# A change to a kernel

A Trainium2 kernel in Tile. Each change is traced through the code before it is run; then its result is given, and at the end why.

## The inputs

From the reference program:

~~~python
D_MODEL = 1024
BATCH = 1
SEQ = 256
DEPTH = 1
ATTN_HEADS = 8
ATTN_HEAD_DIM = 64
ATTN_WIDTH = ATTN_HEADS * ATTN_HEAD_DIM
MOBA_BLOCK = 256
MOBA_TOPK = 3
Q_BLOCK = 128
MLSTM_HEADS = 4
MLSTM_HEAD_DIM = 128
MLSTM_WIDTH = MLSTM_HEADS * MLSTM_HEAD_DIM
MLSTM_CHUNK = 128
CONV_K = 4
SPLIT_SIZES = (ATTN_WIDTH, ATTN_WIDTH, ATTN_WIDTH,
               MLSTM_WIDTH, MLSTM_WIDTH, MLSTM_WIDTH, MLSTM_WIDTH,
               MLSTM_HEADS, MLSTM_HEADS,
               D_MODEL, D_MODEL)
IN_WIDTH = sum(SPLIT_SIZES)
N_GROUPS = 4
EXPERTS_PER_GROUP = 8
N_EXPERTS = N_GROUPS * EXPERTS_PER_GROUP
TOPK_IN_GROUP = 2
EXPERT_FF = 512
ROW_BLOCK = 256
PLE_DIM = 256
EPS = 1e-6
kernel_name = "hybrid_moba_mlstm_hmoe_block"
~~~

The reference program's inputs, by name, type and shape:

~~~text
x: float32 [1, 256, 1024]
p: float32 [1, 1, 256, 256]
mix_norm_g: float32 [1, 1024]
w_in: float32 [1, 1024, 5640]
b_gate: float32 [1, 2048]
conv_w: float32 [1, 4, 1024]
conv_b: float32 [1, 1024]
mlstm_if_b: float32 [1, 8]
mlstm_norm_g: float32 [1, 512]
w_up_attn: float32 [1, 512, 1024]
w_up_mlstm: float32 [1, 512, 1024]
w_out: float32 [1, 1024, 1024]
ffn_norm_g: float32 [1, 1024]
router_group_w: float32 [1, 1024, 4]
router_group_b: float32 [1, 4]
router_expert_w: float32 [1, 1024, 32]
router_expert_b: float32 [1, 32]
expert_w_gate: float32 [1, 32, 1024, 512]
expert_w_up: float32 [1, 32, 1024, 512]
expert_w_down: float32 [1, 32, 512, 1024]
ple_norm_g: float32 [1, 1024]
w_ple_gate: float32 [1, 1024, 1024]
w_ple_proj: float32 [1, 256, 1024]
final_norm_g: float32 [1024]
~~~

## The kernel

This version passes the check below. Parts that the changes do not touch are left out, as marked.

~~~python
from contextlib import ExitStack
import concourse.bass as bass
import concourse.tile as tile
from concourse import mybir
from concourse.bass import ds
from concourse._compat import with_exitstack
F32 = mybir.dt.float32
F32R = mybir.dt.float32r
BF16 = mybir.dt.bfloat16
I32 = mybir.dt.int32
U32 = mybir.dt.uint32
AF = mybir.ActivationFunctionType
OP = mybir.AluOpType
AX = mybir.AxisListType
PSUM = bass.MemoryType.PSUM
P = 128
T = 256
NB = 2
D = 1024
KD = 8
HA, DA = 8, 64
HM, DM = 4, 128
NE, NG, EG = 32, 4, 8
FF = 512
EPS = 1e-6
CAP = 32
QUAD = 4
NQ = NE // QUAD
ESTR = 256
NITEM = 16
NEG = -1.0e30
NRING = 10
LOOP_AT = 3
IN_OFF = dict(aq=0, ak=512, av=1024, mq=1536, mk=2048, mv=2560, mo=3072, mi=3584, mf=3588,
              ga=3592, gm=4616)
@with_exitstack
def layer(ctx: ExitStack, tc: tile.TileContext, A, dbg=None):
    nc = tc.nc
    mm = nc.tensor.matmul
    const = ctx.enter_context(tc.tile_pool(name="const", bufs=1))
    keep = ctx.enter_context(tc.tile_pool(name="keep", bufs=1))
    ring = ctx.enter_context(tc.tile_pool(name="ring", bufs=NRING))
    small = ctx.enter_context(tc.tile_pool(name="small", bufs=2))
    front = ExitStack()
    fc = front.enter_context(tc.tile_pool(name="fc", bufs=1))
    def slot(shape, dt=F32, name="wt"):
        return ring.tile(shape, dt, name=name, tag="ring")
    h = keep.tile([P, NB, D], F32, name="h")
    y = keep.tile([P, NB, D], F32, name="y")
    x_v = A["x"].rearrange("o (b p) d -> p (o b) d", p=P)
    g1r = fc.tile([KD, P], F32, name="g1r")
# ... lines 52 to 54 left out
    rows = fc.tile([76, P], F32, name="rows")
# ... lines 56 to 69 left out
    wif = fc.tile([P, KD, 8], F32, name="wif")
    w_in = A["w_in"].rearrange("o d n -> (o d) n")
    ifb = fc.tile([36, 1], F32, name="ifb")
    def load_if():
        nc.sync.dma_start(out=wif, in_=w_in[:, 3584:3592].rearrange("(k p) n -> p k n", p=P))
        ifb_v = A["mlstm_if_b"].rearrange("o n -> n o")
        nc.sync.dma_start(out=ifb[0:4], in_=ifb_v[0:4])
        nc.sync.dma_start(out=ifb[32:36], in_=ifb_v[4:8])
    wr = fc.tile([P, KD, 8 + NE], F32, name="wr")
    rb = fc.tile([P, 8 + NE], F32, name="rb")
    nc.gpsimd.memset(wr[:, :, NG:8], 0.0)
    nc.gpsimd.memset(rb[:, NG:8], -3.0e38)
    def load_router():
        nc.sync.dma_start(out=wr[:, :, 0:NG],
                            in_=A["router_group_w"].rearrange("o (k p) n -> p (o k) n", p=P))
        nc.sync.dma_start(out=wr[:, :, 8:],
                            in_=A["router_expert_w"].rearrange("o (k p) n -> p (o k) n", p=P))
        nc.sync.dma_start(out=rb[:, 0:NG], in_=A["router_group_b"].to_broadcast([P, NG]))
        nc.sync.dma_start(out=rb[:, 8:], in_=A["router_expert_b"].to_broadcast([P, NE]))
    def load_cols(src, c0, first=False):
        t = slot([P, KD, 512])
        v = src[:, c0:c0 + 512].rearrange("(k p) n -> p k n", p=P)
        if first:
            for f in range(4):
                nc.sync.dma_start(out=t[:, :, f * P:(f + 1) * P], in_=v[:, :, f * P:(f + 1) * P])
            return t
        for q in range(2):
            nc.sync.dma_start(out=t[:, 4 * q:4 * q + 4], in_=v[:, 4 * q:4 * q + 4])
        return t
    def load_rows(src, k0):
        t = slot([P, 4, D])
        v = src[k0 * P:(k0 + 4) * P].rearrange("(k p) n -> p k n", p=P)
        for q in range(2):
            nc.sync.dma_start(out=t[:, 2 * q:2 * q + 2], in_=v[:, 2 * q:2 * q + 2])
        return t
    ident = const.tile([P, P], F32, name="ident")
# ... lines 106 to 108 left out
    mhalf = const.tile([P, 8], F32, name="mhalf")
    nc.gpsimd.memset(mhalf, -0.5)
    XT = slot([P, 2, KD, T], F32R, name="XT")
    nc.gpsimd.memset(XT[:, 0, 0, 0:2].bitcast(F32), 0.0)
    x_hi, x_lo = XT[:, 0], XT[:, 1]
    RW = slot([P, 4096], F32, name="RW")
    raw = RW[:, 0:8 * (T + 3)].rearrange("p (f t) -> p f t", f=8)
    nc.gpsimd.memset(raw[:, :, 0:3], 0.0)
    QK = slot([P, 2, 8, T], F32, name="QK")
    nc.gpsimd.memset(QK[:, 0, 0, 0:1], 0.0)
    aqk, qkc = QK[:, 0], QK[:, 1]
    VV = slot([P, 4096], F32, name="VV")
    av = VV[:, 0:1024].rearrange("p (b n) -> p b n", b=NB)
# ... lines 122 to 130 left out
    YS = slot([P, 2, 2, 4, T], F32R, name="YS")
    nc.gpsimd.memset(YS[:, 0, 0, 0, 0:2].bitcast(F32), 0.0)
    ya_hi, ya_lo, ym_hi, ym_lo = YS[:, 0, 0], YS[:, 0, 1], YS[:, 1, 0], YS[:, 1, 1]
    GT = slot([P, 2, 8, T], F32, name="GT")
# ... lines 135 to 146 left out
    MT = slot([P, 2, KD, T], F32R, name="MT")
    nc.gpsimd.memset(MT[:, 0, 0, 0:2].bitcast(F32), 0.0)
    m_hi, m_lo = MT[:, 0], MT[:, 1]
    identb = const.tile([P, P], BF16, name="identb")
    nc.gpsimd.tensor_copy(out=identb, in_=ident)
    mneg = fc.tile([P, P], BF16, name="mneg")
# ... lines 153 to 155 left out
    mpos = fc.tile([P, P], BF16, name="mpos")
# ... lines 157 to 159 left out
    lower = const.tile([P, P], BF16, name="lower")
# ... lines 161 to 163 left out
    onesb = const.tile([P, P], BF16, name="onesb")
    nc.gpsimd.memset(onesb, 1.0)
    iota_e = const.tile([P, NE], F32, name="iota_e")
    nc.gpsimd.iota(iota_e, pattern=[[1, NE]], base=0, channel_multiplier=0,
                   allow_small_or_imprecise_dtypes=True)
    ones_e = const.tile([P, NE], F32, name="ones_e")
    nc.gpsimd.memset(ones_e, 1.0)
    slot_code = const.tile([P, QUAD, CAP], F32, name="slot_code")
    nc.gpsimd.iota(slot_code, pattern=[[ESTR, QUAD], [1, CAP]], base=0, channel_multiplier=0,
                   allow_small_or_imprecise_dtypes=True)
    ones4 = fc.tile([HM, T], F32, name="ones4")
    nc.gpsimd.memset(ones4, 1.0)
    def rstd_of(out, ss, n, width):
        nc.vector.tensor_scalar(out, ss, 1.0 / n, EPS, op0=OP.mult, op1=OP.add)
        nc.gpsimd.tensor_tensor(out, out, mhalf[:, 0:width], op=OP.pow)
    psf = front.enter_context(tc.tile_pool(name="psf", bufs=2, space=PSUM))
    stage = front.enter_context(tc.tile_pool(name="stage", bufs=3))
    wk = front.enter_context(tc.tile_pool(name="wk", bufs=2))
    def split(dst_hi, dst_lo, src, scale=None):
        if scale is None:
            ins = nc.scalar.activation(dst_hi, src, AF.Copy)
            nc.vector.tensor_tensor(dst_lo, src, dst_hi.bitcast(F32), op=OP.subtract)
        else:
            ins = nc.scalar.activation(dst_hi, src, AF.Copy, scale=scale)
            nc.vector.scalar_tensor_tensor(dst_lo, src, scale, dst_hi.bitcast(F32),
                                           op0=OP.mult, op1=OP.subtract)
        return ins
    pg1 = psf.tile([P, 512], F32, name="pg1", tag="tp")
    nc.tensor.transpose(pg1[:, 0:KD], g1r, ident[0:KD, 0:KD])
    g1c = fc.tile([P, KD], F32, name="g1c")
    nc.vector.tensor_copy(out=g1c, in_=pg1[:, 0:KD])
    cols = const.tile([P, 76], F32, name="cols")
    bgh = fc.tile([P, 16], F32, name="bgh")
    def col(nm, i):
        return cols[:, col_of[nm] + i:col_of[nm] + i + 1]
    def load_columns():
        pcol = psf.tile([P, 512], F32, name="pcol", tag="tp")
        nc.tensor.transpose(pcol[:, 0:76], rows, ident[0:76, 0:76])
        nc.vector.tensor_copy(out=cols, in_=pcol[:, 0:76])
        nc.vector.tensor_scalar(bgh, cols[:, col_of["bg"]:col_of["bg"] + 16], 0.5, None, op0=OP.mult)
    for k in range(0, KD, 2):
        pt = psf.tile([P, 2, T], F32, name="pt", tag="tp")
        for kk in range(2):
            for b in range(NB):
                nc.tensor.transpose(pt[:, kk, b * P:(b + 1) * P], h[:, b, (k + kk) * P:(k + kk + 1) * P], ident)
        for kk in range(2):
            last = split(x_hi[:, k + kk], x_lo[:, k + kk], pt[:, kk], scale=g1c[:, k + kk:k + kk + 1])
    ss = small.tile([P, 8], F32, name="ss")
    r1 = small.tile([P, 8], F32, name="r1", bufs=1)
    for b in range(NB):
        sq = nc.scalar.activation(y[:, b], h[:, b], AF.Square, accum_out=ss[:, b:b + 1])
        tc.add_manual_dep(sq.ins, last.ins.name, mybir.DependencyInfo(
# ... lines 216 to 219 left out
    prt = psf.tile([P, 512], F32, name="prt", tag="tp")
    for b in range(NB):
        nc.tensor.transpose(prt[:, b * P:(b + 1) * P], r1[:, b:b + 1].to_broadcast([P, P]), ident)
    rT = fc.tile([P, T], F32, name="rT")
    nc.vector.tensor_copy(out=rT, in_=prt[:, 0:T])
    def proj_T(wt, kn, nf, ahi, alo, out):
        for f in range(0, nf):
            for k4 in range(0, kn, 4):
                whi = stage.tile([P, 4, P], F32R, name="whi", tag="whi")
                wlo = stage.tile([P, 4, P], F32R, name="wlo", tag="wlo")
                split(whi, wlo, wt(k4, f))
                for kk in range(4):
                    k = k4 + kk
                    mm(out[:, f], whi[:, kk], ahi[:, k], start=(k == 0), stop=False)
                    mm(out[:, f], whi[:, kk], alo[:, k], start=False, stop=False)
                    mm(out[:, f], wlo[:, kk], ahi[:, k], start=False, stop=(k == kn - 1))
    def proj_N(wt, ahi, alo, outs):
        for k in range(KD):
            whi = stage.tile([P, 512], F32R, name="whi", tag="whi")
            wlo = stage.tile([P, 512], F32R, name="wlo", tag="wlo")
            split(whi, wlo, wt[:, k])
            for b in range(NB):
                bs = slice(b * P, (b + 1) * P)
                mm(outs[b], ahi[:, k, bs], whi, start=(k == 0), stop=False)
                mm(outs[b], ahi[:, k, bs], wlo, start=False, stop=False)
                mm(outs[b], alo[:, k, bs], whi, start=False, stop=(k == KD - 1))
    def chunk_T(wt, evac):
        for half in range(2):
            po = psf.tile([P, 2, T], F32, name="po", tag="po", bufs=3)
            proj_T(lambda k, f: wt[:, k:k + 4, half * 256 + f * P:half * 256 + f * P + P], KD, 2, x_hi, x_lo, po)
            evac(2 * half, po)
    rT2 = rT[:, None, :].to_broadcast([P, 2, T])
    for ci, nm in enumerate(("mq", "mk")):
        def evac(f, po, ci=ci):
            i0 = ci * 4 + f
            nc.vector.tensor_tensor(raw[:, i0:i0 + 2, 3:], po, rT2, op=OP.mult)
        chunk_T(wts[nm], evac)
    def conv(i):
        acc = wk.tile([P, T], F32, name="acc", tag="pr")
        nc.scalar.activation(acc, raw[:, i, 0:T], AF.Identity, scale=col("cw", i), bias=col("cb", i))
        for c in range(1, 4):
            nc.vector.scalar_tensor_tensor(acc, raw[:, i, c:c + T], col("cw", 8 * c + i), acc,
                                           op0=OP.mult, op1=OP.add)
        nc.scalar.activation(qkc[:, i], acc, AF.Tanh, scale=0.5)
        nc.vector.scalar_tensor_tensor(qkc[:, i], qkc[:, i], 1.0, acc, op0=OP.add, op1=OP.mult)
    def evac_q(f, po):
        nc.vector.tensor_tensor(aqk[:, f:f + 2], po, rT2, op=OP.mult)
    def evac_k(f, po):
        nc.vector.tensor_tensor(aqk[:, 4 + f:4 + f + 2], po, rT2, op=OP.mult)
    amc = fc.tile([P, NB, 2, HM], F32, name="amc")
    def if_gates():
# ... lines 271 to 274 left out
        pif = psf.tile([P, 2, T], F32, name="pif", tag="po", bufs=3)
# ... lines 276 to 285 left out
        nc.scalar.activation(t0, t0, AF.Exp, scale=-1.0)
        nc.scalar.activation(t0, t0, AF.Ln, bias=1.0)
# ... lines 288 to 293 left out
        pam = psf.tile([P, 512], F32, name="pam", tag="tp")
# ... lines 295 to 300 left out
    def token_proj(nm):
        outs = [psf.tile([P, 512], F32, name="po", tag="po", bufs=3) for _ in range(NB)]
        proj_N(wts[nm], x_hi, x_lo, outs)
        for b in range(NB):
            if nm == "av":
                nc.scalar.activation(av[:, b], outs[b], AF.Copy, scale=r1[:, b:b + 1])
            elif nm == "mv":
                nc.scalar.activation(mva[:, b, :, 0:DM], outs[b].rearrange("p (h d) -> p h d", h=HM), AF.Copy,
                                     scale=r1[:, b:b + 1])
            else:
                nc.scalar.activation(smo[:, b], outs[b], AF.Tanh, scale=r1[:, 2 + b:3 + b])
                nc.gpsimd.tensor_scalar(smo[:, b], smo[:, b], 1.0, 1.0, op0=OP.mult, op1=OP.add)
    def attention(hp):
        pyy = psf.tile([P, 512], F32, name="pyy", tag="at", bufs=3)
        for s in range(2):
            rs_ = slice(64 * s, 64 * s + 64)
            pa = psf.tile([P, 512], F32, name="pa", tag="at", bufs=3)
            for b in range(NB):
                c = slice(0, 128) if b == 0 else slice(128, 384)
                dg = slice(0, 128) if b == 0 else slice(256, 384)
                mm(pa[:, c], aqk[rs_, hp, b * P:(b + 1) * P], aqk[rs_, 4 + hp, 0:P * (b + 1)],
                   start=True, stop=False)
                mm(pa[:, dg], identb, mneg, start=False, stop=True)
            st = small.tile([P, 8], F32, name="st", tag="st")
            nc.vector.tensor_reduce(st[:, 0:1], pa[:, 0:128], axis=AX.X, op=OP.max)
            nc.vector.tensor_reduce(st[:, 1:2], pa[:, 128:384], axis=AX.X, op=OP.max)
            nc.vector.tensor_scalar(st[:, 0:2], st[:, 0:2], -(DA ** -0.5), None, op0=OP.mult)
            pr = wk.tile([P, 384], F32, name="pr", tag="pr")
            nc.scalar.activation(pr[:, 0:128], pa[:, 0:128], AF.Exp, bias=st[:, 0:1], scale=DA ** -0.5,
                                 accum_out=st[:, 2:3])
            nc.scalar.activation(pr[:, 128:384], pa[:, 128:384], AF.Exp, bias=st[:, 1:2], scale=DA ** -0.5,
                                 accum_out=st[:, 3:4])
            nc.vector.reciprocal(st[:, 4:6], st[:, 2:4])
            nc.vector.tensor_scalar(pr[:, 0:128], pr[:, 0:128], st[:, 4:5], None, op0=OP.mult)
            nc.vector.tensor_scalar(pr[:, 128:384], pr[:, 128:384], st[:, 5:6], None, op0=OP.mult)
            ptp = psf.tile([P, 512], F32, name="ptp", tag="tp")
            for j in range(3):
                nc.tensor.transpose(ptp[:, j * P:(j + 1) * P], pr[:, j * P:(j + 1) * P], ident)
            prT = wk.tile([P, 384], F32, name="prT", tag="prT")
            nc.vector.tensor_copy(out=prT, in_=ptp[:, 0:384])
            hd = 2 * hp + s
            mm(pyy[rs_, 0:T], av[:, 0, hd * DA:(hd + 1) * DA], prT[:, 0:T], start=True, stop=False,
               skip_group_check=True)
            mm(pyy[rs_, P:T], av[:, 1, hd * DA:(hd + 1) * DA], prT[:, T:384], start=False, stop=True,
               skip_group_check=True)
        split(ya_hi[:, hp], ya_lo[:, hp], pyy[:, 0:T])
    ssm = small.tile([P, NB, HM], F32, name="ssm")
    def mlstm(hd):
        pE = psf.tile([P, 512], F32, name="pE", tag="at", bufs=3)
        row = ident[0:HM, hd:hd + 1].to_broadcast([HM, P])
        mm(pE[:, 0:T], row, Mx, start=True, stop=False)
        mm(pE[:, 0:P], identb, mpos, start=False, stop=True)
        mm(pE[:, T:384], row, Mx[:, P:T], start=True, stop=False)
        mm(pE[:, T:384], identb, mpos, start=False, stop=True)
        E = wk.tile([P, 384], F32, name="E", tag="pr")
        nc.scalar.activation(E[:, 0:T], pE[:, 0:T], AF.Exp, bias=amc[:, 0, 0, hd:hd + 1], scale=-1.0)
        nc.scalar.activation(E[:, T:384], pE[:, T:384], AF.Exp, bias=amc[:, 1, 0, hd:hd + 1], scale=-1.0)
        pS = psf.tile([P, 512], F32, name="pS", tag="at", bufs=3)
        mm(pS[:, 0:T], qkc[:, 4 + hd, 0:P], qkc[:, hd], start=True, stop=True)
        mm(pS[:, T:384], qkc[:, 4 + hd, P:T], qkc[:, hd, P:T], start=True, stop=True)
        WT = wk.tile([P, 384], F32, name="WT", tag="prT")
        nc.vector.scalar_tensor_tensor(WT, pS[:, 0:384], 0.25 * DM ** -0.5, E, op0=OP.mult, op1=OP.mult)
        pN = psf.tile([P, NB, 256], F32, name="pN", tag="tp")
        mm(pN[:, 0, 0:DM + 1], WT[:, 0:P], mva[:, 0, hd, 0:DM + 1], start=True, stop=True)
        mm(pN[:, 1, 0:DM + 1], WT[:, P:T], mva[:, 0, hd, 0:DM + 1], start=True, stop=False)
        mm(pN[:, 1, 0:DM + 1], WT[:, T:384], mva[:, 1, hd, 0:DM + 1], start=False, stop=True)
        dn = small.tile([P, 2, NB], F32, name="dn", tag="dn")
        nc.vector.tensor_copy(out=dn[:, 0], in_=pN[:, :, DM])
        nc.vector.scalar_tensor_tensor(dn[:, 1], dn[:, 0], -1.0, dn[:, 0], op0=OP.mult, op1=OP.max)
        nc.vector.tensor_tensor(dn[:, 1], dn[:, 1], amc[:, :, 1, hd], op=OP.max)
        nc.vector.reciprocal(dn[:, 0], dn[:, 1])
        sl = slice(hd * DM, (hd + 1) * DM)
        for b in range(NB):
            nc.vector.scalar_tensor_tensor(smo[:, b, sl], pN[:, b, 0:DM], dn[:, 0, b:b + 1], smo[:, b, sl],
                                           op0=OP.mult, op1=OP.mult)
            sq = wk.tile([P, DM], F32, name="sq", tag="pr")
            nc.scalar.activation(sq, smo[:, b, sl], AF.Square, accum_out=ssm[:, b, hd:hd + 1])
    def mlstm_norm():
        rm = small.tile([P, NB, HM], F32, name="rm")
        rstd_of(rm.rearrange("p b h -> p (b h)"), ssm.rearrange("p b h -> p (b h)"), 4 * DM, 8)
        for hd in range(HM):
            for b in range(NB):
                sl = slice(hd * DM, (hd + 1) * DM)
                nc.vector.tensor_scalar(smo[:, b, sl], smo[:, b, sl], rm[:, b, hd:hd + 1], 0.5,
                                        op0=OP.mult, op1=OP.mult)
            pt = psf.tile([P, 512], F32, name="pt", tag="tp")
            for b in range(NB):
                nc.tensor.transpose(pt[:, b * P:(b + 1) * P], smo[:, b, hd * DM:(hd + 1) * DM], ident)
            split(ym_hi[:, hd], ym_lo[:, hd], pt[:, 0:T], scale=col("gml", hd))
    def gate_chunk(gi, c):
        def evac(f, po):
            i = c * 4 + f
            nc.vector.tensor_tensor(GT[:, gi, i:i + 2], po, rT2, op=OP.mult)
            for ff in range(2):
                nc.scalar.activation(GT[:, gi, i + ff], GT[:, gi, i + ff], AF.Tanh, scale=0.5,
                                     bias=bgh[:, gi * 8 + i + ff:gi * 8 + i + ff + 1])
        chunk_T(wts[("ga", "gm")[gi], c], evac)
# ... lines 398 to 422 left out
    for f in range(0, KD, 2):
        pA = psf.tile([P, 2, T], F32, name="po", tag="po", bufs=3)
        wt, c0 = wup[f // 4], (f % 4) * P
        proj_T(lambda k, ff: wt[:, 0, 0:4, c0 + ff * P:c0 + ff * P + P], 4, 2, ya_hi, ya_lo, pA)
        pM = psf.tile([P, 2, T], F32, name="po", tag="po", bufs=3)
        proj_T(lambda k, ff: wt[:, 1, 0:4, c0 + ff * P:c0 + ff * P + P], 4, 2, ym_hi, ym_lo, pM)
        mg = wk.tile([P, 2, T], F32, name="mg", tag="pr")
        mg2 = wk.tile([P, 2, T], F32, name="mg2", tag="prT")
# ... lines 431 to 434 left out
    ss2 = small.tile([P, NB, 2], F32, name="ss2", bufs=1)
    r2 = small.tile([P, NB], F32, name="r2", bufs=1)
    NL = 8 + NE
    plg = [psf.tile([P, 512], F32, name="plg", tag="at", bufs=3) for _ in range(NB)]
    for c in range(2):
        outs = [psf.tile([P, 512], F32, name="po", tag="po", bufs=3) for _ in range(NB)]
        proj_N(wout[c], m_hi, m_lo, outs)
        for b in range(NB):
            hs = h[:, b, c * 512:(c + 1) * 512]
            nc.vector.tensor_tensor(hs, outs[b], hs, op=OP.add)
            nc.scalar.activation(y[:, b, c * 512:(c + 1) * 512], hs, AF.Square, accum_out=ss2[:, b, c:c + 1])
        for k in range(4 * c, 4 * c + 4, 2):
            pt = psf.tile([P, 2, T], F32, name="pt", tag="tp")
# ... lines 448 to 450 left out
            hg = wk.tile([P, 2, T], F32, name="hg", tag="pr")
            for kk in range(2):
                nc.vector.tensor_scalar(hg[:, kk], pt[:, kk], col("g2", k + kk), None, op0=OP.mult)
            for kk in range(2):
                for b in range(NB):
                    mm(plg[b][:, 0:NL], hg[:, kk, b * P:(b + 1) * P], wr[:, k + kk],
                       start=(k + kk == 0), stop=(k + kk == KD - 1))
    nc.vector.tensor_tensor(r2, ss2[:, :, 0], ss2[:, :, 1], op=OP.add)
    rstd_of(r2, r2, D, NB)
    lg = keep.tile([P, NB, NL], F32, name="lg")
    gt = small.tile([P, NB, 8], F32, name="gt", bufs=1)
    gi_ = small.tile([P, NB, 8], U32, name="gi_", bufs=1)
    gf = small.tile([P, NB], F32, name="gf", bufs=1)
# ... lines 464 to 470 left out
    oh = small.tile([P, NB, NG], F32, name="oh", bufs=1)
    nc.vector.tensor_tensor(oh, iota_e[:, None, 0:NG].to_broadcast([P, NB, NG]),
                            gf[:, :, None].to_broadcast([P, NB, NG]), op=OP.is_equal)
    eg = small.tile([P, NB, NG, EG], F32, name="eg", bufs=1)
    nc.vector.tensor_tensor(eg, lg[:, :, 8:].rearrange("p b (g e) -> p b g e", g=NG),
                            oh[:, :, :, None].to_broadcast([P, NB, NG, EG]), op=OP.mult)
    es = small.tile([P, NB, EG], F32, name="es", bufs=1)
    nc.vector.tensor_reduce(es, eg.rearrange("p b g e -> p b e g"), axis=AX.X, op=OP.add)
    et = small.tile([P, NB, 8], F32, name="et", bufs=1)
    ei = small.tile([P, NB, 8], U32, name="ei", bufs=1)
# ... lines 481 to 484 left out
    ef = small.tile([P, 2, NB], F32, name="ef", bufs=1)
    nc.vector.tensor_copy(out=ef, in_=ei[:, :, 0:2].rearrange("p b k -> p k b"))
    eid = keep.tile([P, 2, NB], F32, name="eid")
    nc.vector.scalar_tensor_tensor(eid, gf[:, None, :].to_broadcast([P, 2, NB]), float(EG), ef,
                                   op0=OP.mult, op1=OP.add)
    sk = small.tile([P, 2 * NB, NE], F32, name="sk", bufs=1)
# ... lines 491 to 493 left out
    selb = keep.tile([P, NB, NE], BF16, name="selb")
    nc.vector.tensor_tensor(selb, sk[:, 0:NB], sk[:, NB:], op=OP.add)
    prk = psf.tile([P, 512], F32, name="prk", tag="tp")
# ... lines 497 to 499 left out
    pos = keep.tile([P, 2, NB], F32, name="pos")
# ... lines 501 to 505 left out
    wgt = keep.tile([P, 2, NB], F32, name="wgt")
    ng = small.tile([P, 2, NB], F32, name="ng", bufs=1)
    ge = small.tile([P, NG], F32, name="ge")
    gs = small.tile([P, 2, NB], F32, name="gs", bufs=1)
# ... lines 510 to 512 left out
    for b in range(NB):
        nc.scalar.activation(ge, lg[:, b, 0:NG], AF.Exp, bias=ng[:, 0, b:b + 1], accum_out=gs[:, 0, b:b + 1])
        nc.scalar.activation(wgt[:, 1, b:b + 1], et[:, b, 1:2], AF.Exp, bias=ng[:, 1, b:b + 1])
    nc.vector.scalar_tensor_tensor(gs[:, 0], wgt[:, 1], 1.0, gs[:, 0], op0=OP.add, op1=OP.mult)
    nc.vector.reciprocal(gs[:, 1], gs[:, 0])
    nc.vector.tensor_tensor(wgt, wgt, gs[:, None, 1].to_broadcast([P, 2, NB]), op=OP.mult)
    front.close()
    moe = ExitStack()
    psm = moe.enter_context(tc.tile_pool(name="psm", bufs=1, space=PSUM))
    mo = moe.enter_context(tc.tile_pool(name="mo", bufs=2))
# ... lines 523 to 525 left out
    def load_expert(e):
        gu = []
        for q in range(2):
            t = slot([P, 2, 4, 512])
            nc.sync.dma_start(out=t[:, 0], in_=wg_v[e][:, 4 * q:4 * q + 4])
            nc.sync.dma_start(out=t[:, 1], in_=wu_v[e][:, 4 * q:4 * q + 4])
            gu.append(t)
        dn = slot([P, 4, D])
        for q in range(2):
            nc.sync.dma_start(out=dn[:, 2 * q:2 * q + 2], in_=wd_v[e][:, 2 * q:2 * q + 2])
        return [gu[k // 4][:, :, k % 4] for k in range(KD)], [dn[:, j] for j in range(4)]
    g2k = cols[:, col_of["g2"]:col_of["g2"] + KD]
    def dispatch(off, code, n):
        po = mo.tile([P, 2, NB], F32, name="po_")
        nc.vector.tensor_scalar(po, pos, off, None, op0=OP.subtract)
        oneh = mo.tile([P, 2, NB, n], F32, name="oneh", tag="oneh", bufs=1)
        for k in range(2):
            for b in range(NB):
                nc.vector.tensor_scalar(oneh[:, k, b], code, po[:, k, b:b + 1], r2[:, b:b + 1],
                                        op0=OP.is_equal, op1=OP.mult)
        og = mo.tile([P, NB, n], F32, name="og", bufs=1)
        nc.vector.tensor_tensor(og, oneh[:, 0], oneh[:, 1], op=OP.add)
        xe = mo.tile([P, KD, n], F32, name="xe", bufs=1)
        for k4 in range(0, KD, 4):
            px = psm.tile([P, 4, n], F32, name="px", tag="px", bufs=1)
            for k in range(4):
                kc = (k4 + k) * P
                for b in range(NB):
                    mm(px[:, k], h[:, b, kc:kc + P], og[:, b], start=(b == 0), stop=(b == NB - 1))
            nc.vector.tensor_tensor(xe[:, k4:k4 + 4], px, g2k[:, k4:k4 + 4, None].to_broadcast([P, 4, n]),
                                    op=OP.mult)
        dw2 = mo.tile([P, 2, NB, n], F32, name="dw2", tag="oneh", bufs=1)
        for k in range(2):
            for b in range(NB):
                nc.vector.tensor_scalar(dw2[:, k, b], code, po[:, k, b:b + 1], wgt[:, k, b:b + 1],
                                        op0=OP.is_equal, op1=OP.mult)
        dw = mo.tile([P, NB, n], F32, name="dw", bufs=1)
        nc.vector.tensor_tensor(dw, dw2[:, 0], dw2[:, 1], op=OP.add)
        pt = psm.tile([P, NB, P], F32, name="pdw", tag="tp", bufs=2)
        for b in range(NB):
            nc.tensor.transpose(pt[0:n, b], dw[:, b], ident)
        dwT = mo.tile([P, NB, P], F32, name="dwT")
        nc.scalar.activation(dwT[0:n], pt[0:n], AF.Copy)
        return dwT, xe
    def expert(wts, xe, i, eo, row):
        gu, dn = wts
        pg = psm.tile([P, 2, P], F32, name="pg", tag="pg", bufs=2)
        for k in range(KD):
            for j in range(4):
                mm(pg[32 * j:32 * j + 32], xe[:, k, 32 * i:32 * i + 32], gu[k][:, :, j * P:(j + 1) * P],
                   start=(k == 0), stop=(k == KD - 1))
        sg = mo.tile([P, P], F32, name="sg")
        nc.scalar.activation(sg, pg[:, 0], AF.Silu)
        hid = mo.tile([P, P], F32, name="hid")
        nc.vector.tensor_tensor(hid, sg, pg[:, 1], op=OP.mult)
        pt = psm.tile([P, P], F32, name="pht", tag="tp", bufs=2)
        nc.tensor.transpose(pt, hid, ident)
        hT = mo.tile([P, P], F32, name="hT")
        nc.vector.tensor_copy(out=hT, in_=pt)
        pd = psm.tile([P, 256], F32, name="pd", tag="pd", bufs=1)
        for j in range(4):
            for c in range(4):
                mm(pd[32 * c:32 * c + 32], hT[:, 32 * j:32 * j + 32], dn[j][:, c * 256:(c + 1) * 256],
                   start=(j == 0), stop=(j == 3))
        for c in range(4):
            dst = eo[row:row + 32, c * 256:(c + 1) * 256]
            if c % 2:
                nc.vector.tensor_copy(out=dst, in_=pd[32 * c:32 * c + 32])
            else:
                nc.scalar.activation(dst, pd[32 * c:32 * c + 32], AF.Copy)
    def combine(dwT, eo, n, base):
        for b in range(NB):
            for c in range(2):
                ps = psm.tile([P, 512], F32, name="ps", tag="ps", bufs=2)
                mm(ps, dwT[0:n, b], eo[0:n, c * 512:(c + 1) * 512], start=True, stop=True)
                cs = slice(c * 512, (c + 1) * 512)
                nc.vector.tensor_tensor(y[:, b, cs], ps, base[:, b, cs], op=OP.add)
    code = slot_code.rearrange("p a b -> p (a b)")
    def overflow():
        prk = psm.tile([P, 512], F32, name="prk2", tag="tp", bufs=2)
        mm(prk[:, 0:NE], onesb, selb[:, 0], start=True, stop=False)
        mm(prk[:, 0:NE], onesb, selb[:, 1], start=False, stop=True)
        cnt = small.tile([P, NE], F32, name="cnt", bufs=1)
        nc.vector.tensor_copy(out=cnt, in_=prk[:, 0:NE])
        iota_i = small.tile([P, NITEM], F32, name="iota_i", bufs=1)
        nc.gpsimd.iota(iota_i, pattern=[[1, NITEM]], base=0, channel_multiplier=0,
                       allow_small_or_imprecise_dtypes=True)
        nblk = small.tile([P, NE], F32, name="nblk", bufs=1)
        nc.vector.tensor_scalar(nblk, cnt, float(CAP), None, op0=OP.is_gt)
        for i in range(2, T // CAP):
            nc.vector.scalar_tensor_tensor(nblk, cnt, float(CAP * i), nblk, op0=OP.is_gt, op1=OP.add)
        incl = small.tile([P, NE], F32, name="incl", bufs=1)
        nc.vector.tensor_tensor_scan(incl, ones_e, nblk, 0.0, op0=OP.mult, op1=OP.add)
        le = mo.tile([P, NITEM, NE], F32, name="le", tag="oneh", bufs=1)
        nc.vector.tensor_tensor(le, incl[:, None, :].to_broadcast([P, NITEM, NE]),
                                iota_i[:, :, None].to_broadcast([P, NITEM, NE]), op=OP.is_le)
        it_e = small.tile([P, NITEM], F32, name="it_e", bufs=1)
        nc.vector.tensor_reduce(it_e, le, axis=AX.X, op=OP.add)
        nc.vector.tensor_tensor(le, le, incl[:, None, :].to_broadcast([P, NITEM, NE]), op=OP.mult)
        it_b = small.tile([P, NITEM], F32, name="it_b", bufs=1)
        nc.vector.tensor_reduce(it_b, le, axis=AX.X, op=OP.max)
        nc.vector.tensor_tensor(it_b, iota_i, it_b, op=OP.subtract)
        nc.vector.tensor_scalar(it_b, it_b, float(CAP), float(CAP), op0=OP.mult, op1=OP.add)
        nc.vector.scalar_tensor_tensor(it_b, it_e, float(ESTR), it_b, op0=OP.mult, op1=OP.add)
        it_ei = small.tile([1, NITEM], I32, name="it_ei", bufs=1)
        nc.vector.tensor_scalar(it_ei, it_e[0:1], float(NE - 1), None, op0=OP.min)
        n_it = small.tile([1, 1], I32, name="n_it", bufs=1)
        nc.vector.tensor_copy(out=n_it, in_=incl[0:1, NE - 1:NE])
        n_rv = nc.values_load(n_it[0:1, 0:1], min_val=0, max_val=NITEM,
                              skip_runtime_bounds_check_because="number of blocks by construction")
        with tc.For_i(0, n_rv, 1):
            e_rv = nc.values_load(it_ei[0:1, 0:1], engines=[mybir.EngineType.SP], min_val=0, max_val=NE - 1,
                                  skip_runtime_bounds_check_because="clamped")
            gu, dn = [], []
            for k in range(KD):
                t = mo.tile([P, 2, 512], F32, name="ov", tag="ov")
                for a, src in enumerate((wg_v, wu_v)):
                    nc.sync.dma_start(out=t[:, a], in_=src[ds(e_rv, 1)].rearrange("e p k n -> p (e k) n")[:, k])
                gu.append(t)
            for j in range(4):
                t = mo.tile([P, D], F32, name="ov", tag="ov")
                nc.sync.dma_start(out=t, in_=wd_v[ds(e_rv, 1)].rearrange("e p k n -> p (e k) n")[:, j])
                dn.append(t)
            dwT, xe = dispatch(it_b[:, 0:1], code[:, 0:CAP], CAP)
            eo = mo.tile([P, D], F32, name="eo", bufs=1)
            expert((gu, dn), xe, 0, eo, 0)
            combine(dwT, eo, CAP, y)
            sh = small.tile([P, NITEM], F32, name="sh", bufs=1)
            nc.vector.tensor_copy(out=sh[:, 0:NITEM - 1], in_=it_b[:, 1:])
            nc.vector.tensor_copy(out=it_b[:, 0:NITEM - 1], in_=sh[:, 0:NITEM - 1])
            shi = small.tile([1, NITEM], I32, name="shi", bufs=1)
            nc.vector.tensor_copy(out=shi[:, 0:NITEM - 1], in_=it_ei[:, 1:])
            nc.vector.tensor_copy(out=it_ei[:, 0:NITEM - 1], in_=shi[:, 0:NITEM - 1])
    def embed():
        wpp = slot([P, 2, D], name="wpp")
        nc.sync.dma_start(out=wpp, in_=A["w_ple_proj"].rearrange("o (k p) n -> p (o k) n", p=P))
        ES = slot([P, 4096], name="ES")
        pin = ES[:, 0:512].rearrange("p (b n) -> p b n", b=NB)
        pT = ES[:, 512:1024].rearrange("p (k t) -> p k t", k=2)
        pe = ES[:, 1024:3072].rearrange("p (b n) -> p b n", b=NB)
        gfin = ES[:, 3072:4096]
        nc.sync.dma_start(out=pin, in_=A["p"].rearrange("l o (b p) d -> p (l o b) d", p=P))
        nc.sync.dma_start(out=gfin, in_=A["final_norm_g"].rearrange("(o d) -> o d", o=1).to_broadcast([P, D]))
        pp = psm.tile([P, 2, T], F32, name="pp", tag="tp", bufs=2)
        for k in range(2):
            for b in range(NB):
                nc.tensor.transpose(pp[:, k, b * P:(b + 1) * P], pin[:, b, k * P:(k + 1) * P], ident)
        nc.scalar.activation(pT, pp, AF.Copy)
        for b in range(NB):
            for c in range(2):
                ps = psm.tile([P, 512], F32, name="ps", tag="ps", bufs=2)
                for k in range(2):
                    mm(ps, pT[:, k, b * P:(b + 1) * P], wpp[:, k, c * 512:(c + 1) * 512],
                       start=(k == 0), stop=(k == 1))
                nc.scalar.activation(pe[:, b, c * 512:(c + 1) * 512], ps, AF.Copy, scale=0.5)
        return pe, gfin
    def gate_weights():
        wpg = A["w_ple_gate"].rearrange("o d n -> (o d) n")
        out = []
        for q in range(2):
            wt = load_rows(wpg, 4 * q)
            hi = slot([P, 4, D], F32R, name="ghi")
            lo = slot([P, 4, D], F32R, name="glo")
            for k in range(4):
                split(hi[:, k], lo[:, k], wt[:, k])
            out.append((hi, lo))
        return out
    for q in range(NQ):
        dwT, xe = dispatch(float(q * QUAD * ESTR), code, P)
        eo = mo.tile([P, D], F32, name="eo", bufs=1)
        for i in range(QUAD):
            wt = load_expert(q * QUAD + i)
            expert(wt, xe, i, eo, 32 * i)
        combine(dwT, eo, P, h if q == 0 else y)
        if q == LOOP_AT:
            overflow()
    pe, gfin = embed()
    gw = gate_weights()
    moe.close()
    tl = ctx.enter_context(tc.tile_pool(name="tl", bufs=2))
    pst = ctx.enter_context(tc.tile_pool(name="pst", bufs=2, space=PSUM))
    ss3 = small.tile([P, 8], F32, name="ss3", bufs=1)
    r3 = small.tile([P, 8], F32, name="r3", bufs=1)
    HT = slot([P, 2, KD, T], F32R, name="HT")
    for b in range(NB):
        for k in range(0, KD, 4):
            pt = pst.tile([P, 4, P], F32, name="pt", tag="tp")
            for kk in range(4):
                nc.tensor.transpose(pt[:, kk], y[:, b, (k + kk) * P:(k + kk + 1) * P], ident)
            for kk in range(4):
                split(HT[:, 0, k + kk, b * P:(b + 1) * P], HT[:, 1, k + kk, b * P:(b + 1) * P], pt[:, kk],
                      scale=col("g3", k + kk))
    for b in range(NB):
        scr = tl.tile([P, D], F32, name="scr", tag="scr")
        nc.scalar.activation(scr, y[:, b], AF.Square, accum_out=ss3[:, b:b + 1])
    rstd_of(r3[:, 0:NB], ss3[:, 0:NB], D, NB)
    nc.vector.tensor_scalar(r3[:, 0:NB], r3[:, 0:NB], 0.5, None, op0=OP.mult)
    out_v = A["out"].rearrange("o (b p) d -> p (o b) d", p=P)
    for b in range(NB):
        bs = slice(b * P, (b + 1) * P)
        for c in range(2):
            cs = slice(c * 512, (c + 1) * 512)
            ps = pst.tile([P, 512], F32, name="ps", tag="ps", bufs=4)
            for k in range(KD):
                hi, lo = gw[k // 4]
                mm(ps, HT[:, 0, k, bs], hi[:, k % 4, cs], start=(k == 0), stop=False)
                mm(ps, HT[:, 0, k, bs], lo[:, k % 4, cs], start=False, stop=False)
                mm(ps, HT[:, 1, k, bs], hi[:, k % 4, cs], start=False, stop=(k == KD - 1))
            sg = tl.tile([P, 512], F32, name="sg3")
            nc.scalar.activation(sg, ps, AF.Tanh, scale=r3[:, b:b + 1])
            nc.vector.scalar_tensor_tensor(sg, sg, 1.0, pe[:, b, cs], op0=OP.add, op1=OP.mult)
            nc.vector.tensor_tensor(y[:, b, cs], y[:, b, cs], sg, op=OP.add)
            nc.scalar.activation(sg, y[:, b, cs], AF.Square, accum_out=ss3[:, 2 + 2 * b + c:3 + 2 * b + c])
        nc.vector.tensor_tensor(r3[:, 2 + b:3 + b], ss3[:, 2 + 2 * b:3 + 2 * b], ss3[:, 3 + 2 * b:4 + 2 * b], op=OP.add)
        rstd_of(r3[:, 2 + b:3 + b], r3[:, 2 + b:3 + b], D, 1)
        for c in range(2):
            cs = slice(c * 512, (c + 1) * 512)
            nc.vector.scalar_tensor_tensor(y[:, b, cs], y[:, b, cs], r3[:, 2 + b:3 + b], gfin[:, cs],
                                           op0=OP.mult, op1=OP.mult)
            nc.sync.dma_start(out=out_v[:, b, cs], in_=y[:, b, cs])
_INS = ["x", "p", "mix_norm_g", "w_in", "b_gate", "conv_w", "conv_b", "mlstm_if_b", "mlstm_norm_g",
        "w_up_attn", "w_up_mlstm", "w_out", "ffn_norm_g", "router_group_w", "router_group_b",
        "router_expert_w", "router_expert_b", "expert_w_gate", "expert_w_up", "expert_w_down",
        "ple_norm_g", "w_ple_gate", "w_ple_proj", "final_norm_g"]
def kernel(**inputs):
# ... lines 751 to 755 left out
    for name in _INS:
        a = _np.ascontiguousarray(inputs[name])
        arrays[f"in_{name}"] = a
        A[name] = nc.dram_tensor(f"in_{name}", a.shape, mybir.dt.from_np(a.dtype), kind="ExternalInput").ap()
    A["out"] = nc.dram_tensor("out", (1, T, D), F32, kind="ExternalOutput").ap()
# ... lines 761 to 765 left out
~~~

## The check

Each version is built for the chip and then run in the instruction-level simulator with its race detector on. The run must end, and the outputs must be finite and agree with the reference within bounds. A version can fail by a data race, a semaphore race, a deadlock, NaN or inf, wrong values, a read of memory that it has not written, or a refusal by the build. The simulator fills memory that was never written with NaN and refuses most reads of bytes that still belong to an earlier tile. Tile gives a tile its slot at its first write; tiles of one tag take their slots in the order in which the code first writes them, while other ready work may be reordered; a deadlock over slots is found when the kernel is built. The race detector takes semaphore waits and drains, with what follows from them, as order. Queue order serves between TensorE's matmuls and transposes, except in the row-tile case below; on another engine it does not order a compute instruction's write after an earlier compute instruction's read, whatever the distance. It also counts as data races, when nothing orders them, two engines on one PSUM bank and 32-partition quadrant, reads included; two matmuls from different row tiles of one tiling mode into one bank and quadrant; and two Pool instructions in which different Q7 cores both read or both write the same 16 partitions, the cores being counted from each operand's start partition. A wait on an engine's compute instruction covers its earlier compute instructions. Most reads of SBUF or PSUM bytes last written under another tensor's name are refused, padding included.

## Change 1, to the kernel above

~~~diff
--- before.py
+++ after.py
@@ -29,6 +29,7 @@
 ESTR = 256
 NITEM = 16
 NEG = -1.0e30
+NWARM = 34
 NRING = 10
 LOOP_AT = 3
 IN_OFF = dict(aq=0, ak=512, av=1024, mq=1536, mk=2048, mv=2560, mo=3072, mi=3584, mf=3588,
@@ -311,24 +312,26 @@
                 nc.scalar.activation(smo[:, b], outs[b], AF.Tanh, scale=r1[:, 2 + b:3 + b])
                 nc.gpsimd.tensor_scalar(smo[:, b], smo[:, b], 1.0, 1.0, op0=OP.mult, op1=OP.add)
     def attention(hp):
-        pyy = psf.tile([P, 512], F32, name="pyy", tag="at", bufs=3)
+        halves = [slice(0, 64), slice(64, 128)]
+        pa = [psf.tile([P, 512], F32, name="pa", tag="at", bufs=3) for _ in range(2)]
+        for b in range(NB):
+            c = slice(0, 128) if b == 0 else slice(128, 384)
+            dg = slice(0, 128) if b == 0 else slice(256, 384)
+            for s in range(2):
+                mm(pa[s][:, c], aqk[halves[s], hp, b * P:(b + 1) * P], aqk[halves[s], 4 + hp, 0:P * (b + 1)],
+                   start=True, stop=False)
+            for s in range(2):
+                mm(pa[s][:, dg], identb, mneg, start=False, stop=True)
+        prT = []
         for s in range(2):
-            rs_ = slice(64 * s, 64 * s + 64)
-            pa = psf.tile([P, 512], F32, name="pa", tag="at", bufs=3)
-            for b in range(NB):
-                c = slice(0, 128) if b == 0 else slice(128, 384)
-                dg = slice(0, 128) if b == 0 else slice(256, 384)
-                mm(pa[:, c], aqk[rs_, hp, b * P:(b + 1) * P], aqk[rs_, 4 + hp, 0:P * (b + 1)],
-                   start=True, stop=False)
-                mm(pa[:, dg], identb, mneg, start=False, stop=True)
             st = small.tile([P, 8], F32, name="st", tag="st")
-            nc.vector.tensor_reduce(st[:, 0:1], pa[:, 0:128], axis=AX.X, op=OP.max)
-            nc.vector.tensor_reduce(st[:, 1:2], pa[:, 128:384], axis=AX.X, op=OP.max)
+            nc.vector.tensor_reduce(st[:, 0:1], pa[s][:, 0:128], axis=AX.X, op=OP.max)
+            nc.vector.tensor_reduce(st[:, 1:2], pa[s][:, 128:384], axis=AX.X, op=OP.max)
             nc.vector.tensor_scalar(st[:, 0:2], st[:, 0:2], -(DA ** -0.5), None, op0=OP.mult)
             pr = wk.tile([P, 384], F32, name="pr", tag="pr")
-            nc.scalar.activation(pr[:, 0:128], pa[:, 0:128], AF.Exp, bias=st[:, 0:1], scale=DA ** -0.5,
+            nc.scalar.activation(pr[:, 0:128], pa[s][:, 0:128], AF.Exp, bias=st[:, 0:1], scale=DA ** -0.5,
                                  accum_out=st[:, 2:3])
-            nc.scalar.activation(pr[:, 128:384], pa[:, 128:384], AF.Exp, bias=st[:, 1:2], scale=DA ** -0.5,
+            nc.scalar.activation(pr[:, 128:384], pa[s][:, 128:384], AF.Exp, bias=st[:, 1:2], scale=DA ** -0.5,
                                  accum_out=st[:, 3:4])
             nc.vector.reciprocal(st[:, 4:6], st[:, 2:4])
             nc.vector.tensor_scalar(pr[:, 0:128], pr[:, 0:128], st[:, 4:5], None, op0=OP.mult)
@@ -336,13 +339,15 @@
             ptp = psf.tile([P, 512], F32, name="ptp", tag="tp")
             for j in range(3):
                 nc.tensor.transpose(ptp[:, j * P:(j + 1) * P], pr[:, j * P:(j + 1) * P], ident)
-            prT = wk.tile([P, 384], F32, name="prT", tag="prT")
-            nc.vector.tensor_copy(out=prT, in_=ptp[:, 0:384])
-            hd = 2 * hp + s
-            mm(pyy[rs_, 0:T], av[:, 0, hd * DA:(hd + 1) * DA], prT[:, 0:T], start=True, stop=False,
-               skip_group_check=True)
-            mm(pyy[rs_, P:T], av[:, 1, hd * DA:(hd + 1) * DA], prT[:, T:384], start=False, stop=True,
-               skip_group_check=True)
+            prT.append(wk.tile([P, 384], F32, name="prT", tag="prT"))
+            nc.vector.tensor_copy(out=prT[s], in_=ptp[:, 0:384])
+        pyy = psf.tile([P, 512], F32, name="pyy", tag="at", bufs=3)
+        for j in range(2):
+            for s in range(2):
+                hd = 2 * hp + s
+                mm(pyy[halves[s], P * j:T], av[:, j, hd * DA:(hd + 1) * DA],
+                   prT[s][:, 0:T] if j == 0 else prT[s][:, T:384], start=(j == 0), stop=(j == 1),
+                   skip_group_check=True)
         split(ya_hi[:, hp], ya_lo[:, hp], pyy[:, 0:T])
     ssm = small.tile([P, NB, HM], F32, name="ssm")
     def mlstm(hd):
@@ -442,7 +447,8 @@
         for b in range(NB):
             hs = h[:, b, c * 512:(c + 1) * 512]
             nc.vector.tensor_tensor(hs, outs[b], hs, op=OP.add)
-            nc.scalar.activation(y[:, b, c * 512:(c + 1) * 512], hs, AF.Square, accum_out=ss2[:, b, c:c + 1])
+            nc.scalar.activation(y[:, b, c * 512:(c + 1) * 512], hs, AF.Square, scale=D ** -0.5,
+                                 accum_out=ss2[:, b, c:c + 1])
         for k in range(4 * c, 4 * c + 4, 2):
             pt = psf.tile([P, 2, T], F32, name="pt", tag="tp")
             for b in range(NB):
@@ -455,8 +461,10 @@
                 for b in range(NB):
                     mm(plg[b][:, 0:NL], hg[:, kk, b * P:(b + 1) * P], wr[:, k + kk],
                        start=(k + kk == 0), stop=(k + kk == KD - 1))
-    nc.vector.tensor_tensor(r2, ss2[:, :, 0], ss2[:, :, 1], op=OP.add)
-    rstd_of(r2, r2, D, NB)
+    nc.vector.scalar_tensor_tensor(r2, ss2[:, :, 0], EPS, ss2[:, :, 1], op0=OP.add, op1=OP.add)
+    nc.gpsimd.tensor_tensor(r2, r2, mhalf[:, 0:NB], op=OP.pow)
+    for b in range(NB):
+        nc.scalar.activation(y[:, b], h[:, b], AF.Copy, scale=r2[:, b:b + 1])
     lg = keep.tile([P, NB, NL], F32, name="lg")
     gt = small.tile([P, NB, 8], F32, name="gt", bufs=1)
     gi_ = small.tile([P, NB, 8], U32, name="gi_", bufs=1)
@@ -516,6 +524,9 @@
     nc.vector.scalar_tensor_tensor(gs[:, 0], wgt[:, 1], 1.0, gs[:, 0], op0=OP.add, op1=OP.mult)
     nc.vector.reciprocal(gs[:, 1], gs[:, 0])
     nc.vector.tensor_tensor(wgt, wgt, gs[:, None, 1].to_broadcast([P, 2, NB]), op=OP.mult)
+    pw = psf.tile([P, 512], F32, name="pw", tag="po", bufs=3)
+    for _ in range(NWARM):
+        mm(pw, identb, rT.bitcast(BF16), start=True, stop=True)
     front.close()
     moe = ExitStack()
     psm = moe.enter_context(tc.tile_pool(name="psm", bufs=1, space=PSUM))
@@ -538,29 +549,26 @@
     def dispatch(off, code, n):
         po = mo.tile([P, 2, NB], F32, name="po_")
         nc.vector.tensor_scalar(po, pos, off, None, op0=OP.subtract)
-        oneh = mo.tile([P, 2, NB, n], F32, name="oneh", tag="oneh", bufs=1)
-        for k in range(2):
-            for b in range(NB):
-                nc.vector.tensor_scalar(oneh[:, k, b], code, po[:, k, b:b + 1], r2[:, b:b + 1],
-                                        op0=OP.is_equal, op1=OP.mult)
+        eq = mo.tile([P, 2 * NB, n], F32, name="eq", tag="oneh", bufs=1)
+        nc.vector.tensor_tensor(eq, code[:, None, :].to_broadcast([P, 2 * NB, n]),
+                                po.rearrange("p k b -> p (k b)")[:, :, None].to_broadcast([P, 2 * NB, n]),
+                                op=OP.is_equal)
         og = mo.tile([P, NB, n], F32, name="og", bufs=1)
-        nc.vector.tensor_tensor(og, oneh[:, 0], oneh[:, 1], op=OP.add)
+        nc.vector.tensor_tensor(og, eq[:, 0:NB], eq[:, NB:], op=OP.add)
         xe = mo.tile([P, KD, n], F32, name="xe", bufs=1)
         for k4 in range(0, KD, 4):
             px = psm.tile([P, 4, n], F32, name="px", tag="px", bufs=1)
             for k in range(4):
                 kc = (k4 + k) * P
                 for b in range(NB):
-                    mm(px[:, k], h[:, b, kc:kc + P], og[:, b], start=(b == 0), stop=(b == NB - 1))
+                    mm(px[:, k], y[:, b, kc:kc + P], og[:, b], start=(b == 0), stop=(b == NB - 1))
             nc.vector.tensor_tensor(xe[:, k4:k4 + 4], px, g2k[:, k4:k4 + 4, None].to_broadcast([P, 4, n]),
                                     op=OP.mult)
-        dw2 = mo.tile([P, 2, NB, n], F32, name="dw2", tag="oneh", bufs=1)
-        for k in range(2):
-            for b in range(NB):
-                nc.vector.tensor_scalar(dw2[:, k, b], code, po[:, k, b:b + 1], wgt[:, k, b:b + 1],
-                                        op0=OP.is_equal, op1=OP.mult)
         dw = mo.tile([P, NB, n], F32, name="dw", bufs=1)
-        nc.vector.tensor_tensor(dw, dw2[:, 0], dw2[:, 1], op=OP.add)
+        for b in range(NB):
+            nc.vector.tensor_scalar(dw[:, b], eq[:, b], wgt[:, 0, b:b + 1], None, op0=OP.mult)
+            nc.vector.scalar_tensor_tensor(dw[:, b], eq[:, NB + b], wgt[:, 1, b:b + 1], dw[:, b],
+                                           op0=OP.mult, op1=OP.add)
         pt = psm.tile([P, NB, P], F32, name="pdw", tag="tp", bufs=2)
         for b in range(NB):
             nc.tensor.transpose(pt[0:n, b], dw[:, b], ident)
@@ -593,13 +601,13 @@
                 nc.vector.tensor_copy(out=dst, in_=pd[32 * c:32 * c + 32])
             else:
                 nc.scalar.activation(dst, pd[32 * c:32 * c + 32], AF.Copy)
-    def combine(dwT, eo, n, base):
+    def combine(dwT, eo, n):
         for b in range(NB):
             for c in range(2):
                 ps = psm.tile([P, 512], F32, name="ps", tag="ps", bufs=2)
                 mm(ps, dwT[0:n, b], eo[0:n, c * 512:(c + 1) * 512], start=True, stop=True)
                 cs = slice(c * 512, (c + 1) * 512)
-                nc.vector.tensor_tensor(y[:, b, cs], ps, base[:, b, cs], op=OP.add)
+                nc.vector.tensor_tensor(h[:, b, cs], ps, h[:, b, cs], op=OP.add)
     code = slot_code.rearrange("p a b -> p (a b)")
     def overflow():
         prk = psm.tile([P, 512], F32, name="prk2", tag="tp", bufs=2)
@@ -649,7 +657,7 @@
             dwT, xe = dispatch(it_b[:, 0:1], code[:, 0:CAP], CAP)
             eo = mo.tile([P, D], F32, name="eo", bufs=1)
             expert((gu, dn), xe, 0, eo, 0)
-            combine(dwT, eo, CAP, y)
+            combine(dwT, eo, CAP)
             sh = small.tile([P, NITEM], F32, name="sh", bufs=1)
             nc.vector.tensor_copy(out=sh[:, 0:NITEM - 1], in_=it_b[:, 1:])
             nc.vector.tensor_copy(out=it_b[:, 0:NITEM - 1], in_=sh[:, 0:NITEM - 1])
@@ -687,7 +695,7 @@
             hi = slot([P, 4, D], F32R, name="ghi")
             lo = slot([P, 4, D], F32R, name="glo")
             for k in range(4):
-                split(hi[:, k], lo[:, k], wt[:, k])
+                split(hi[:, k], lo[:, k], wt[:, k], scale=col("g3", 4 * q + k))
             out.append((hi, lo))
         return out
     for q in range(NQ):
@@ -696,52 +704,63 @@
         for i in range(QUAD):
             wt = load_expert(q * QUAD + i)
             expert(wt, xe, i, eo, 32 * i)
-        combine(dwT, eo, P, h if q == 0 else y)
+        combine(dwT, eo, P)
         if q == LOOP_AT:
             overflow()
     pe, gfin = embed()
+    HT = slot([P, 2, KD, T], F32R, name="HT")
+    for k in range(0, KD, 4):
+        for b in range(NB):
+            bs = slice(b * P, (b + 1) * P)
+            pt = psm.tile([P, 4, P], F32, name="pt", tag="tp", bufs=2)
+            for kk in range(4):
+                nc.tensor.transpose(pt[:, kk], h[:, b, (k + kk) * P:(k + kk + 1) * P], ident)
+            last = split(HT[:, 0, k:k + 4, bs], HT[:, 1, k:k + 4, bs], pt)
     gw = gate_weights()
     moe.close()
     tl = ctx.enter_context(tc.tile_pool(name="tl", bufs=2))
-    pst = ctx.enter_context(tc.tile_pool(name="pst", bufs=2, space=PSUM))
+    pst = ctx.enter_context(tc.tile_pool(name="pst", bufs=1, space=PSUM))
     ss3 = small.tile([P, 8], F32, name="ss3", bufs=1)
     r3 = small.tile([P, 8], F32, name="r3", bufs=1)
-    HT = slot([P, 2, KD, T], F32R, name="HT")
-    for b in range(NB):
-        for k in range(0, KD, 4):
-            pt = pst.tile([P, 4, P], F32, name="pt", tag="tp")
-            for kk in range(4):
-                nc.tensor.transpose(pt[:, kk], y[:, b, (k + kk) * P:(k + kk + 1) * P], ident)
-            for kk in range(4):
-                split(HT[:, 0, k + kk, b * P:(b + 1) * P], HT[:, 1, k + kk, b * P:(b + 1) * P], pt[:, kk],
-                      scale=col("g3", k + kk))
-    for b in range(NB):
-        scr = tl.tile([P, D], F32, name="scr", tag="scr")
-        nc.scalar.activation(scr, y[:, b], AF.Square, accum_out=ss3[:, b:b + 1])
+    for b in range(NB):
+        sq = nc.scalar.activation(y[:, b], h[:, b], AF.Square, accum_out=ss3[:, b:b + 1])
+        tc.add_manual_dep(sq.ins, last.ins.name, mybir.DependencyInfo(
+            mybir.DependencyClass.NoSync, mybir.DependencyReason.DATA), reason="after the splits")
     rstd_of(r3[:, 0:NB], ss3[:, 0:NB], D, NB)
     nc.vector.tensor_scalar(r3[:, 0:NB], r3[:, 0:NB], 0.5, None, op0=OP.mult)
     out_v = A["out"].rearrange("o (b p) d -> p (o b) d", p=P)
-    for b in range(NB):
-        bs = slice(b * P, (b + 1) * P)
+    pg = [[pst.tile([P, 512], F32, name=f"pg{b}{c}") for c in range(2)] for b in range(NB)]
+    for q in range(2):
+        hi, lo = gw[q]
+        for b in range(NB):
+            bs = slice(b * P, (b + 1) * P)
+            for c in range(2):
+                cs = slice(c * 512, (c + 1) * 512)
+                for kk in range(4):
+                    k = 4 * q + kk
+                    mm(pg[b][c], HT[:, 0, k, bs], hi[:, kk, cs], start=(k == 0), stop=False)
+                    mm(pg[b][c], HT[:, 0, k, bs], lo[:, kk, cs], start=False, stop=False)
+                    mm(pg[b][c], HT[:, 1, k, bs], hi[:, kk, cs], start=False, stop=(k == KD - 1))
+    for b in range(NB):
         for c in range(2):
             cs = slice(c * 512, (c + 1) * 512)
-            ps = pst.tile([P, 512], F32, name="ps", tag="ps", bufs=4)
-            for k in range(KD):
-                hi, lo = gw[k // 4]
-                mm(ps, HT[:, 0, k, bs], hi[:, k % 4, cs], start=(k == 0), stop=False)
-                mm(ps, HT[:, 0, k, bs], lo[:, k % 4, cs], start=False, stop=False)
-                mm(ps, HT[:, 1, k, bs], hi[:, k % 4, cs], start=False, stop=(k == KD - 1))
             sg = tl.tile([P, 512], F32, name="sg3")
-            nc.scalar.activation(sg, ps, AF.Tanh, scale=r3[:, b:b + 1])
+            nc.scalar.activation(sg, pg[b][c], AF.Tanh, scale=r3[:, b:b + 1])
             nc.vector.scalar_tensor_tensor(sg, sg, 1.0, pe[:, b, cs], op0=OP.add, op1=OP.mult)
-            nc.vector.tensor_tensor(y[:, b, cs], y[:, b, cs], sg, op=OP.add)
-            nc.scalar.activation(sg, y[:, b, cs], AF.Square, accum_out=ss3[:, 2 + 2 * b + c:3 + 2 * b + c])
-        nc.vector.tensor_tensor(r3[:, 2 + b:3 + b], ss3[:, 2 + 2 * b:3 + 2 * b], ss3[:, 3 + 2 * b:4 + 2 * b], op=OP.add)
-        rstd_of(r3[:, 2 + b:3 + b], r3[:, 2 + b:3 + b], D, 1)
+            nc.vector.tensor_tensor(h[:, b, cs], h[:, b, cs], sg, op=OP.add)
+            nc.scalar.activation(sg, h[:, b, cs], AF.Square, scale=D ** -0.5,
+                                 accum_out=ss3[:, 2 + 2 * b + c:3 + 2 * b + c])
+        rb_ = r3[:, 2 + b:3 + b]
+        nc.vector.scalar_tensor_tensor(rb_, ss3[:, 2 + 2 * b:3 + 2 * b], EPS, ss3[:, 3 + 2 * b:4 + 2 * b],
+                                       op0=OP.add, op1=OP.add)
+        nc.gpsimd.tensor_tensor(rb_, rb_, mhalf[:, 0:1], op=OP.pow)
         for c in range(2):
             cs = slice(c * 512, (c + 1) * 512)
-            nc.vector.scalar_tensor_tensor(y[:, b, cs], y[:, b, cs], r3[:, 2 + b:3 + b], gfin[:, cs],
-                                           op0=OP.mult, op1=OP.mult)
+            nc.vector.tensor_tensor(y[:, b, cs], h[:, b, cs], gfin[:, cs], op=OP.mult)
+            if c:
+                nc.vector.tensor_scalar(y[:, b, cs], y[:, b, cs], rb_, None, op0=OP.mult)
+            else:
+                nc.scalar.activation(y[:, b, cs], y[:, b, cs], AF.Copy, scale=rb_)
             nc.sync.dma_start(out=out_v[:, b, cs], in_=y[:, b, cs])
 _INS = ["x", "p", "mix_norm_g", "w_in", "b_gate", "conv_w", "conv_b", "mlstm_if_b", "mlstm_norm_g",
         "w_up_attn", "w_up_mlstm", "w_out", "ffn_norm_g", "router_group_w", "router_group_b",
~~~

### Trace

1. Hunks in order.
- `NWARM = 34`: new constant.
- `attention`: two `pa` live together, `pyy` moved last (tag "at", 3 bufs); two `prT` live (wk, 2 bufs).
- `ss2` Square gets `scale=D ** -0.5`.
- `r2` formed directly; `y = h*r2` written.
- `pw` (tag "po"): 34 warm matmuls reading `rT.bitcast(BF16)`.
- `dispatch`: `eq` [P,4,n] (tag "oneh") replaces `oneh`/`dw2`; matmul reads `y`.
- `combine` and both callers: accumulate into `h`.
- `gate_weights`: g3 scale moves to the weights.
- `HT` moved before `gate_weights`, psm tag "tp", tile [P,4,P].
- Tail: `pst` bufs=1, four `pg` tiles; final norm from `h`.

2. Scores. Does `start=True` wipe an open group? Order in `pa[0]`: b=0 start on 0:128, mask on 0:128; b=1 start on 128:384, mask on 256:384. The Trainium skill's page "PSUM — Partial Sum Buffer" states that a first matmul clears the written-bits, not the data, over the bank and the quadrants it writes. At the b=1 start, group 0:128 is finished, so its data stays. The s=0 and s=1 matmuls use row tiles 0 and 64 but different tiles, hence different banks. The mask matmul uses K=128, a different tiling mode from the K=64 score matmul. No same-mode pair of row tiles meets in one bank.

3. Slots in attention. First writes for "at": `pa[0]`, `pa[1]`, `pyy`, three tiles on 3 bufs. The next call's `pa[0]` needs one release; old `pa[0]` is freed after its Exp, which depends on nothing later. `prT[0]` and `prT[1]` fill both wk slots until the `pyy` matmuls, which need only `pyy`'s slot. That slot comes from an earlier call's tile, whose readers are all traced earlier. `mlstm`'s `WT` waits for those matmuls. No cycle forms.

4. `pyy` flags. Order: (j0,s0) start, partitions 0:64, columns 0:256; (j0,s1) start, partitions 64:128; (j1,s0) adds on 128:256; (j1,s1) likewise. The second start clears quadrants 2 and 3 only, so s0's bits in quadrants 0 and 1 survive. Operands: j=0 takes `prT[s][:, 0:256]` into `0:T`; j=1 takes `prT[s][:, 256:384]` into `128:256`, equal to the old indices. All four have K=128 from partition 0, so they differ in column tile only.

5. `r2`. Square of `scale*hs` sums to ss/D, so `r2 = (ss0/D + EPS) + ss1/D`, then pow −0.5 on GpSimd in SBUF. This equals the old value. `y[:, b]` overwrites the Square scratch; Tile tracks the write-after-write on the tile.

6. `pw`. `rT` is [P,256] fp32, bitcast to [P,512] bf16: N=512, one bank. Both operands are bf16 and `rT` was written by `tensor_copy(out=rT, ...)`. Can it produce NaN? Odd halves are the top of finite floats. Even halves are low mantissa bits; their bf16 exponent field is all ones for about 1 in 256 patterns. `rT` holds 256 distinct token values, so at least one NaN or inf pattern occurs with chance about 1 − (255/256)^256 ≈ 63%. It lands in `pw`. No line reads `pw`, and each matmul has `start=True`. Later users of that bank (`px`, `pg`, `ps`, transposes) open with a start and overwrite before reading. So the value cannot reach `out`. Whether the simulator stops on a non-finite operand or an unread result, the Trainium skill does not say. This remains an open risk of kind E. The tag "po" already has 3 bufs, so no bank is added.

7. `dispatch`. `po` flattened "(k b)" gives index 2k+b. `eq[:, 0:NB]` is k=0 and `eq[:, NB:]` is k=1, so `og[b] = eq[k0,b] + eq[k1,b]`. The factor `r2` has moved into `y`: `y.T @ og` equals the old `h.T @ (og*r2)`. `dw[b] = eq[b]*wgt[0,b] + eq[NB+b]*wgt[1,b]` matches `dw2[0]+dw2[1]`. Both broadcast inputs start at partition 0. `eq` is 4×128×4 = 2048 bytes, as `oneh` was; `le` is 16×32×4 = 2048. `le` is last read before the loop, so `eq` inside the loop finds the slot free.

8. Roles of `h` and `y`. Does any dispatch read a modified input? `y` is written at step 5 and next by the tail Square, after all dispatches for q=0..7 and the overflow loop. `h` accumulates: q=0 gives h+moe0, q=3 adds its quad and then overflow items, q=7 the last. The old code reached the same sum in `y`. Earlier readers of `h` (router transposes, the `y` copy) are traced before the first `combine`.

9. `HT` block. `pt` [P,4,128] fp32 is 2048 bytes, one bank; tag "tp" in psm already holds [P,512]. Bank count: px 1, tp 2, pg 2, pd 1, ps 2 = 8, unchanged. `split` writes `HT[:, 0, k:k+4, bs]`, shape [P,4,128], matching `pt`. Trips (0,0), (0,1), (4,0), (4,1) cover all k and both blocks. ScalarE and VectorE both read `pt`, but the subtract reads `dst_hi`, which orders it after the copy.

10. g3. `load_rows(wpg, 4*q)` puts row (4q+k)·128+p at `wt[p, k]`; `col("g3", 4q+k)` is the gain for that same feature on partition p, as its old use on `HT[:, 0, k]` shows. Scaling the weight row equals scaling the activation. The scaled `split` has `wt` and `hi` in SBUF from partition 0, with an SBUF pointer scalar.

11. Ring, 10 slots. Order now: `wpp`, `ES`, `HT`, `wt0`, `hi0`, `lo0`, `wt1`, `hi1`, `lo1`: nine tiles. `HT` is first written after the last `combine`, and tiles of the tag follow code order, so `wt0` loads later. `HT` needs only `h` and a free slot; expert tiles are released by then. Nine of ten suffices without a cycle.

12. Tail. Four distinct names `pg00`..`pg11`, each its own tag by default, 4 banks after `moe.close()`. Each has start at k=0 (q=0) and stop at k=7 (q=1); interleaved groups sit in separate banks. The manual dependency copies the form of the first one, whose ending (lines 216 to 219) is left out; the data dependences on `h` and `y` stand without it. `ss3[:, 0:2]` is unscaled and uses `rstd_of(..., D, NB)`. Columns 2..5 are scaled, and `rb_` adds EPS before pow: b=0 reads 2 and 3, b=1 reads 4 and 5. Output is `h*gfin*rb_`. The tile `scr` is gone, so space shrinks. The store of `y[:, b, cs]` follows its in-place scaling by tile dependence.

13. Weighing. No certain fault was found in indices, flags, slots or banks. The riskiest new access is the read of `rT.bitcast(BF16)`, likely holding non-finite bf16 patterns; it is closed for the output by `start=True, stop=True` into `pw`, which nothing reads. A stop on non-finite values met on the way is the remaining possibility, ahead of a build refusal. The version is expected to pass.

Verdict before the run: it passes the check (chance of passing: 62 in 100).

### Result

The version produced NaN or inf.

~~~text
NonfiniteError: rT_254 has 128 nan elements, 0.1953125%
~~~

## Trying a fix

Step 6 found this risk. The message names `rT_254`, read as `rT.bitcast(BF16)` by the `pw` matmuls: 128 of 128×512 elements, equal to one bf16 column over all partitions. The operand itself must be finite; `onesb`, broadcast fourfold, keeps N=512 without another SBUF tile.

~~~diff
--- before.py
+++ after.py
@@ -525,7 +525,7 @@
     nc.vector.reciprocal(gs[:, 1], gs[:, 0])
     nc.vector.tensor_tensor(wgt, wgt, gs[:, None, 1].to_broadcast([P, 2, NB]), op=OP.mult)
-    pw = psf.tile([P, 512], F32, name="pw", tag="po", bufs=3)
+    pw = psf.tile([P, 4, P], F32, name="pw", tag="po", bufs=3)
     for _ in range(NWARM):
-        mm(pw, identb, rT.bitcast(BF16), start=True, stop=True)
+        mm(pw, identb, onesb[:, None, :].to_broadcast([P, 4, P]), start=True, stop=True)
     front.close()
     moe = ExitStack()
~~~

Every moving element is now 1.0 from a full memset, and the stationary identity is finite, so these 34 matmuls meet no NaN. `pw` still takes 2048 bytes, one bank of tag `po`, and SBUF does not grow. The new risk is a zero-step middle dimension on a moving operand; three-dimensional operands and broadcasts each occur elsewhere. The rewritten dispatch and tail may hide a later fault, but their indices, flags and bank counts hold on recount. Chance of passing: 87 in 100.

The patched version passed the check.

The run confirms that, with a finite moving operand, the check passes; it was not run on a chip. It also shows the fourfold zero-step view of `onesb` to be accepted. The patch cures the fault for the check and adds no order. All `NWARM` matmuls and N=512 stay; only the varied data of `rT` is given up. No other printed line reads fp32 data as bf16. No run tested the other hunks alone.

## Why change 1 failed

The rule that decides comes from the message and the check's list: a NaN in a matmul's operand stops the run, even when nothing reads the result. Before the change the printed lines read `rT` only as fp32, through `rT2`, where its values are finite. No printed line reads `pw`.

On a chip. Only the checker objects to this; by the code and the pages no harm to the result on a chip follows (not run).

The trace in hindsight. Step 6 found the line and the mechanism: "at least one NaN or inf pattern occurs with chance about 1 − (255/256)^256 ≈ 63%". On its assumption of evenly spread low bits the number holds, and NaN alone gives about the same. Step 13 named a stop on the way as the remaining possibility, yet expected a pass at 62 in 100. That gave weight, without support, to a check that passes over an operand whose result nothing reads. The check lists "NaN or inf" as a failure apart from wrong values, so that 63%, against no other fault found, called for a forecast of NaN or inf.

Step 6 also listed transposes among users that "open with a start", though no flag is printed on them.

To carry over. When a change feeds a matmul, a warm-up one included, with computed fp32 data bitcast to bf16, count the chance that a low half forms a NaN pattern. Treat a likely NaN operand as a failure of this check even if the result is never read.
